# A change to a kernel

A Trainium2 kernel in raw Bass. Each change is traced through the code before it is run; then its result is given, and at the end why.

## The inputs

From the reference program:

~~~python
D_MODEL = 2048
BATCH = 1
SEQ = 256
DEPTH = 1
HEAD_DIM = 64
D_MIX = D_MODEL
N_MIX_HEADS = D_MIX // HEAD_DIM
N_CONV_GROUPS = N_MIX_HEADS // 4
N_FOX_HEADS = (N_MIX_HEADS - N_CONV_GROUPS) // 2
N_NSA_HEADS = N_MIX_HEADS - N_CONV_GROUPS - N_FOX_HEADS
NSA_GROUP = 4
N_NSA_KV = N_NSA_HEADS // NSA_GROUP
D_FOX = N_FOX_HEADS * HEAD_DIM
D_NSA = N_NSA_HEADS * HEAD_DIM
D_NSA_KV = N_NSA_KV * HEAD_DIM
D_CONV = N_CONV_GROUPS * HEAD_DIM
IN_SPLITS = (D_FOX, D_FOX, D_FOX, N_FOX_HEADS,
             D_NSA, D_NSA_KV, D_NSA_KV, D_NSA_KV, D_NSA_KV, D_NSA_KV, D_NSA_KV, 3 * N_NSA_HEADS,
             D_CONV, D_CONV)
D_IN = sum(IN_SPLITS)
D_FF = 4 * D_MODEL
Q_BLOCK = 128
CMP_LEN = 32
CMP_STRIDE = 16
SEL_LEN = 64
N_SEL = 16
WINDOW = 512
CONV_WIDTH = 31
N_BUCKETS = 32
MAX_DISTANCE = 128
EPS = 1e-6
NEG = -1e30
BIG = 1e9
kernel_name = "hybrid_fox_nsa_conformer_adaln_trunk"
_drawn_inputs = setup_inputs
def setup_inputs(seed: int = 0) -> dict:
    key = jax.random.key(seed)
    ks = jax.random.split(key, 24)
    n = jax.random.normal
    f32 = jnp.float32
    L, Dh = CMP_LEN, HEAD_DIM
    return {
        "x": n(ks[0], (BATCH, SEQ, D_MODEL), f32),
        "c": n(ks[1], (BATCH, D_MODEL), f32),
        "w_mod": n(ks[2], (DEPTH, D_MODEL, 6 * D_MODEL), f32) * (0.5 * D_MODEL ** -0.5),
        "b_mod": n(ks[3], (DEPTH, 6 * D_MODEL), f32) * 0.02,
        "norm1_g": 1.0 + 0.05 * n(ks[4], (DEPTH, D_MODEL), f32),
        "w_in": n(ks[5], (DEPTH, D_MODEL, D_IN), f32) * D_MODEL ** -0.5,
        "b_f": jax.random.uniform(ks[6], (DEPTH, N_FOX_HEADS), f32, 3.0, 6.0),
        "w_cmp_k": n(ks[7], (DEPTH, L, Dh, Dh), f32) * (L * Dh) ** -0.5,
        "w_cmp_v": n(ks[8], (DEPTH, L, Dh, Dh), f32) * (L * Dh) ** -0.5,
        "pos_cmp": n(ks[9], (DEPTH, L, Dh), f32) * 0.5,
        "conv_w": n(ks[10], (DEPTH, CONV_WIDTH, D_CONV), f32) * CONV_WIDTH ** -0.5,
        "conv_b": n(ks[11], (DEPTH, D_CONV), f32) * 0.02,
        "conv_ln_g": 1.0 + 0.05 * n(ks[12], (DEPTH, D_CONV), f32),
        "conv_ln_b": n(ks[13], (DEPTH, D_CONV), f32) * 0.02,
        "w_out": n(ks[14], (DEPTH, D_MIX, D_MODEL), f32) * D_MIX ** -0.5,
        "norm2_g": 1.0 + 0.05 * n(ks[15], (DEPTH, D_MODEL), f32),
        "w_mlp1": n(ks[16], (DEPTH, D_MODEL, D_FF), f32) * D_MODEL ** -0.5,
        "w_mlp2": n(ks[17], (DEPTH, D_FF, D_MODEL), f32) * D_FF ** -0.5,
        "rel_bias": n(ks[18], (N_BUCKETS, N_NSA_HEADS), f32) * 0.5,
        "final_g": 1.0 + 0.05 * n(ks[19], (D_MODEL,), f32),
    }
def setup_inputs(seed=0):
    import zlib
    import numpy as np
    out = dict(_drawn_inputs(seed))
    spreads = {}
    factors = {'norm1_g': 6.885,
     'b_f': 4.004,
     'conv_b': 29.718,
     'conv_ln_g': 24.863,
     'conv_ln_b': 62.929,
     'rel_bias': 2.702,
     'norm2_g': 4.973,
     'pos_cmp': 3.029}
    for name, (base, spread) in spreads.items():
        noise = np.random.default_rng([zlib.crc32(name.encode()), seed]).standard_normal(out[name].shape)
        drawn = base * np.exp(spread * noise) if base else spread * noise
        out[name] = __import__('jax').numpy.asarray(drawn.astype(out[name].dtype))
    for name, factor in factors.items():
        out[name] = (out[name] * factor).astype(out[name].dtype)
    return out
~~~

## The kernel

This version passes the check below. Parts that the changes do not touch are left out, as marked.

~~~python
import math
from contextlib import ExitStack
import numpy as np
import concourse.bass as bass
from concourse import mybir
P = 128
D = 2048
S = 256
TT = S // P
KT = D // P
FF = 4 * D
HD = 64
NFOX = 12
NNSA = 12
# ... lines 15 to 22 left out
GW = 512
# ... lines 24 to 28 left out
QUARTERS = 4
HALVES = 8
# ... lines 31 to 60 left out
G_OUT = N_IN
G_MLP = G_OUT + 4
# ... lines 63 to 71 left out
FOX_STEPS = NFOX + 1
# ... lines 73 to 79 left out
OUT_PAIR = (1, 0, 2, 3)
EARLY_PAIR = (None, None, 1, 0)
OUT_END = [last_half(i, range(8)) for i in range(4)]
EARLY_END = [last_half(i, range(3)) for i in range(4)]
LAST_OUT = IN_HALVES + OUT_HALVES - 1
BY_TILE = 4
RAW_B = (1, 2, 3)
PRE_ITEMS = 4
# ... lines 88 to 98 left out
NSA_TURN = NSA_SLOT + AHEAD
# ... lines 100 to 118 left out
def pairs(step):
    first, count, t = (0, NFOX, step) if step < FOX_STEPS else (NFOX, 2 * NNSA, step - FOX_STEPS)
# ... lines 121 to 145 left out
FIRST_UP += [(i, j) for j in range(4, 8) for i in range(4)]
UP_PAIR = (0, 1, 2, 3)
END_ORDER = (4, 5, 6, 7, 0, 1, 2, 3)
# ... lines 149 to 154 stand in the diff
def view(ap, dims, shift=0):
    return bass.AP(ap.tensor, ap.offset + shift, [list(ap.ap[0])] + [list(d) for d in dims])
def build(nc, x_d, c_d, wmod_d, bcol_d, bmod_d, n1_d, n2_d, fg_d, main_d, tail_d, bf_d, wck_d, wcv_d, pos_d,
          convw_d, convb_d, lng_d, lnb_d, rel_d, onehot_d, out_d):
# ... lines 159 to 164 stand in the diff
            return where.enter_context(nc.sbuf_tensor(name, shape, dt))
        def sem(name):
            return ctx.enter_context(nc.semaphore(name))
        raw = [sb(f"raw{i}", [P, 4 * GW]) for i in range(4)]
        w_hi = [sb(f"w_hi{i}", [P, 2 * GW], f32r) for i in range(4)]
# ... lines 170 to 175 stand in the diff
        tri = sb("tri", [P, P])
        causal = sb("causal", [P, S])
        neg_id = sb("neg_id", [P, NFOX])
# ... lines 179 to 216 left out
        def at(name, start, shape, dt=f32):
            return nc.alloc_sbuf_tensor_at(name, shape, dt, offset=arena_at + start)
        def in_hold(name, start, shape, dt=f32):
            return nc.alloc_sbuf_tensor_at(name, shape, dt, offset=hold_at + start)
        K = 1024
# ... lines 222 to 254 left out
        f_split = at("f_split", AT_XN + 20 * K, [P, 3 * P], f32r)
        fox_hi = at("fox_hi", 0, [P, 6, S], f32r)
        fox_lo = at("fox_lo", 6 * K, [P, 6, S], f32r)
# ... lines 258 to 263 stand in the diff
        xn2 = at("xn2", 48 * K, [P, TT, D])
        late = at("late", 48 * K, [P, 2, D])
        late_raw = [at(f"late_raw{i}", start, [P, D]) for i, start in enumerate((0, 8 * K, 32 * K, 40 * K))]
        h2_f = [at(f"h2_f{i}", 64 * K + 2 * K * i, [P, 2 * S]) for i in range(2)]
        upd = at("upd", 64 * K, [P, TT * GW])
        relu = at("relu", 64 * K, [P, 4 * S])
        u_hi = at("u_hi", 0, [P, KT, S], f32r)
# ... lines 271 to 276 stand in the diff
        rstd_b = in_hold("rstd_b", 30 * K, [P, S])
        p_cmp_t = z_t[:, 21:24, :]
        var_b, root_b, inv_b, newton_b = (conv_in[:, i, 0:S] for i in range(4))
        quad = [ctx.enter_context(nc.psum_tensor(f"quad{i}", [P, 4 * GW], f32)) for i in range(2)]
        pair = [quad[i // 2][:, i % 2 * 2 * GW:(i % 2 + 1) * 2 * GW] for i in range(4)]
# ... lines 282 to 293 left out
        raw_full = [sem(f"raw_full{i}") for i in range(4)]
        mod_full = [sem(f"mod_full{i}") for i in range(2)]
        late_full = [sem(f"late_full{i}") for i in range(4)]
        hi_done = sem("hi_done")
        lo_done = sem("lo_done")
        pe_half = sem("pe_half")
        evac_act = sem("evac_act")
        evac_dve = sem("evac_dve")
# ... lines 302 to 314 left out
        raw_ps = sem("raw_ps")
# ... lines 316 to 322 left out
        xn_ok = sem("xn_ok")
        xn_act = sem("xn_act")
        late_ok = sem("late_ok")
        last_sum = sem("last_sum")
# ... lines 327 to 336 left out
        u_ready = sem("u_ready")
# ... lines 338 to 383 left out
        up_used = sem("up_used")
        up_square = sem("up_square")
# ... lines 386 to 390 left out
        x2_sum = sem("x2_sum")
        fg_in = sem("fg_in")
        y_gain = sem("y_gain")
# ... lines 394 to 400 stand in the diff
            by_feature = bank[:, :].rearrange("p (k t) -> p k t", k=4)
            if g == CA:
                return [(conv_in[:, :, CONV_W - 1:], by_feature)]
            if g == CG:
                return [(conv_y[:, :, :], by_feature)]
            by_token = bank[:, :].rearrange("p (t n) -> p t n", t=TT)
# ... lines 407 to 435 left out
        def _(sp):
            def weights(g, q):
                sp.wait_ge(lo_done, (g - 1) * 8 + 2 * q + 2)
                sp.dma_start(raw[q][:, :], main_d[g * 4 + q, :, :]).then_inc(raw_full[q], 16)
            def modulation(m, slot):
                sp.wait_ge(mod_step, m)
                sp.dma_start(mod_raw[slot][:, :], wmod_d[m, :, :]).then_inc(mod_full[slot], 16)
            def late_modulation(j):
                if j >= LATE_SLOTS:
                    sp.wait_ge(mod_step, MOD_LATE + j - LATE_SLOTS + 2)
                dst, full, _ = late_buffer(j)
# ... lines 447 to 455 left out
            def early_modulation(m, steps):
                sp.wait_ge(mod_step, steps)
                dst, full, _ = mod_buffer(m)
# ... lines 459 to 473 left out
            def small_loads():
# ... lines 475 to 479 left out
                for dst, src in loads:
                    sp.dma_start(dst, src).then_inc(small_in, 16)
            def next_quarter(r):
                sp.wait_ge(lo_done, 2 * (r - 4) + 2)
                g, q = IN_QUARTERS[r] if r < N_IN_Q else (None, None)
                if g == TL:
                    sp.dma_start(raw[r % 4][:, 0:4 * TAIL], tail_d[q, :, :]).then_inc(raw_full[r % 4], 16)
                else:
                    sp.dma_start(raw[r % 4][:, :], main_d[r, :, :]).then_inc(raw_full[r % 4], 16)
# ... lines 489 to 491 left out
            for turn, (half, _) in enumerate(TURNS):
# ... lines 493 to 502 left out
                if turn == X2_TURN:
                    sp.wait_ge(mt_ps, 6)
                    for tt in range(TT):
                        sp.dma_start(x2[:, tt, 0:2 * GW], x_d[tt * P:(tt + 1) * P, 0:2 * GW]).then_inc(x2_in, 16)
                    late_modulation(3)
                if turn == NSA_TURN + 12:
                    sp.wait_ge(pe_half, max(EARLY_END[2:] + [last_half(i, range(3)) for i in range(2)]))
                    late_modulation(2)
            sp.wait_ge(x2_sum, 3)
            sp.wait_ge(pe_half, IN_HALVES + OUT_HALVES - 3)
            late_modulation(4)
            late_modulation(5)
            m = MOD_LATE + LATE_SLOTS
            def mlp_loads(q):
# ... lines 517 to 523 stand in the diff
                    weights(G_MLP + n // 8 + 1, n // 2 % 4)
                for _ in range(LATE_LOADS.get(n, 0)):
                    late_modulation(m - MOD_LATE)
                    m += 1
# ... lines 528 to 537 stand in the diff
                        sp.wait_ge(done, 2 * tt + n + 1)
                        cols = slice(*parts[n])
                        sp.dma_start(out_d[tt * P:(tt + 1) * P, cols], y_out[tt][:, cols]).then_inc(y_out_s, 16)
            sp.wait_ge(y_out_s, 8 * 16)
        @block.gpsimd
        def _(pool):
# ... lines 544 to 567 left out
            nc.gpsimd.memset(bias_p[:, :], NEG).then_inc(consts, 1)
            def compressed_zeros():
                pool.wait_ge(pe_half, IN_HALVES)
                pool.wait_ge(mt_ps, 3)
# ... lines 572 to 577 stand in the diff
                    for i in (2, 3):
                        pool.wait_ge(early_scaled, i - 1)
                        pool.dma_start(early[i - 2][:, :].rearrange("p (t n) -> p t n", t=TT),
                                       x_d[:, i * GW:(i + 1) * GW].rearrange("(t p) n -> p t n", p=P),
                                       accum_op=ALU.add).then_inc(early_x, 16)
                a = acc[1 - s]
                pool.wait_ge(mod_step, (1, MOD_G2 + 1)[s])
# ... lines 585 to 590 stand in the diff
            act.wait_ge(c_in, 16)
            A(c_tmp[:, :], c_col[:, :], ACT.Sigmoid).then_inc(c_sig, 1)
            def sqrt_table(n):
# ... lines 594 to 604 left out
            for n in range(2):
                act.wait_ge(c_ps, n + 1)
                cols = slice(n * (D // 2), (n + 1) * (D // 2))
                A(acc[0][:, cols], quad[0][:, cols], ACT.Copy).then_inc(c_row, 1)
# ... lines 609 to 611 left out
            def scale_x(half):
                act.wait_ge(rstd_ok, 1)
                cols = slice(half * (D // 2), (half + 1) * (D // 2))
                for tt in range(TT):
                    A(x_a[:, tt, cols], x_a[:, tt, cols], ACT.Copy, scale=rstd[:, tt:tt + 1]).then_inc(xn_ok, 1)
            def copy_x(b):
                act.wait_ge(xt_ps, b + 1)
                A(xn_t[:, 2 * b:2 * b + 2, :], aux[b % 2][:, :].rearrange("p (k t) -> p k t", k=2),
                  ACT.Copy).then_inc(xt_ok, 1)
            def weight_hi(g, j, width=GW, end=False):
                act.wait_ge(raw_full[j // 2], (g + 1) * 16)
                dst = end_hi[j - 4] if end else w_hi[j % 4]
# ... lines 624 to 629 stand in the diff
                act.wait_ge(col_ok, b + 1)
                act.wait_ge(xt_ok, b + 1)
                if b >= 2:
# ... lines 633 to 637 left out
                A(act_hi[:, 2 * b:2 * b + 2, :], h_f[b % 2][:, :].rearrange("p (k t) -> p k t", k=2), ACT.Copy)\
                    .then_inc(h_hi, 1)
            def bias_rows():
                act.wait_ge(consts, 1)
                act.wait_ge(bias_ps, 1)
                A(bias_p[:, P - 1:P - 1 + S], aux[3][0:NNSA, 0:S], ACT.Copy, scale=SCALE).then_inc(bias_row, 1)
                act.wait_ge(bias_row, 1)
                act.dma_start(bias_scratch[:, :], bias_p[:, :]).then_inc(bias_out, 16)
            def copy_result(u):
                act.wait_ge(pe_half, UNIT_END[u])
# ... lines 648 to 717 left out
            for turn, (half, step) in enumerate(TURNS):
# ... lines 719 to 735 left out
                if step is not None:
                    scored, transposed, _ = pairs(step)
# ... lines 738 to 768 left out
                if turn in (NSA_TURN - PRE_ITEMS + 1, NSA_TURN - PRE_ITEMS + 2):
                    part = turn - NSA_TURN + PRE_ITEMS - 1
# ... lines 771 to 822 left out
            def normalized(b):
# ... lines 824 to 826 left out
                else:
                    act.wait_ge(xt_ps, KT // 2 + b - KT // 4 + 1)
                    A(late_tile(b), aux[b % 2][:, :], ACT.Copy).then_inc(late_ok, 1)
            def first_relu(i):
                if i:
                    act.wait_ge(u_ready, i)
                A(relu[:, :], pair[UP_PAIR[i]][:, :], ACT.Relu).then_inc(up_used, 1)
            def copy_rest(q, i):
                act.wait_ge(u_ready, q * 4 + i)
                banks = quad[i % 2][:, :].rearrange("p (m h t) -> p m h t", m=4, h=2)
                A(relu[:, :].rearrange("p (k t) -> p k t", k=4), banks[:, :, 1, :], ACT.Copy).then_inc(up_copy, 1)
            def cast_up(q, i):
                act.wait_ge(up_square, q * 4 + (i - 3))
# ... lines 840 to 842 left out
            for n in range(4, 8 * HALVES):
# ... lines 844 to 849 left out
                for i in range(4):
                    if n == relu_half(i):
                        act.wait_ge(pe_half, G_MLP * 8 + 28 + i + 1)
                        first_relu(i)
                weight_hi(G_MLP + n // 8, n % 8)
            def mlp_quarter(q, final=False):
                for i in range(8):
                    g = q * 8 + (G_MLP + i)
                    for j in range(HALVES):
                        if j == 4 and 1 <= i <= 4:
                            act.wait_ge(pe_half, g * 8)
# ... lines 861 to 866 stand in the diff
                        if final and (i, j) == (5, 2):
                            act.wait_ge(pe_mod, 5)
                            for cg in range(4):
                                A(acc[0][:, cg * GW:(cg + 1) * GW], aux[cg][:, :], ACT.Copy)\
# ... lines 871 to 876 stand in the diff
                            squares(2, 2, SUMS - 1, mod_raw)
            with act.Fori(1, QUARTERS - 1) as q:
                mlp_quarter(q)
            mlp_quarter(QUARTERS - 1, final=True)
# ... lines 881 to 895 left out
        def _(pe):
            mm = nc.tensor.matmul
            def feature_rows(par, j, k, kk, begin, end):
                for m in range(4):
                    out = pair[par][:, m * S:(m + 1) * S]
                    cols = slice(kk * GW + m * P, kk * GW + (m + 1) * P)
                    hi, lo = w_hi[j % 4][:, cols], w_lo[j % 4][:, cols]
# ... lines 903 to 906 left out
            def merged_rows(par, j, k, kk, begin, end):
                for m in range(4):
                    out = quad[par][:, m * GW:(m + 1) * GW]
                    cols = slice(kk * GW + m * P, kk * GW + (m + 1) * P)
                    mm(out, w_hi[j % 4][:, cols], act_both[:, k, :, :].rearrange("p h t -> p (h t)"),
                       start=begin, stop=False, skip_group_check=True)
                    last = mm(out[:, 0:S], w_lo[j % 4][:, cols], act_hi[:, k, :], start=False, stop=end,
                              skip_group_check=True)
                return last
            def token_rows(par, j, k, kk, a_hi, a_lo, begin, end, width=GW, tiles=range(TT), weights=None):
                for tt in tiles:
                    out = pair[par][:, tt * GW:tt * GW + width]
                    cols = slice(kk * width, (kk + 1) * width)
# ... lines 920 to 928 stand in the diff
                    pe.wait_ge(lo_done, g * 8 + (j + 1))
                    for kk in range(2):
                        k = 2 * j + kk
                        last = merged_rows(par, j, k, kk, k == 0, k == KT - 1)
                    last.then_inc(pe_half, 1)
            def down_group(q, cg, gates=False):
                g = q * 8 + (G_MLP + 4 + cg)
                for j in range(HALVES):
                    if gates and j == 6:
                        pe.wait_ge(up_used, 4 * QUARTERS)
                        pe.wait_ge(mod_step, 6 * KT + 1)
                        rows(0, [aux[n][:, :] for n in range(4)])
                    pe.wait_ge(u_ready, q * 4 + (j // 2 + 1))
                    pe.wait_ge(lo_done, g * 8 + (j + 1))
# ... lines 943 to 948 stand in the diff
                for tt in range(TT):
                    for n, j in enumerate(END_ORDER):
                        if tt == 0:
                            pe.wait_ge(u_ready, (QUARTERS - 1) * 4 + (j // 2 + 1))
                            pe.wait_ge(lo_done, g * 8 + (n + 1))
                        weights = (w_hi[j], w_lo[j]) if j < 4 else (end_hi[j - 4], end_lo[j - 4])
# ... lines 955 to 959 left out
            def half_in(n):
                u, j = HALF_AT[n]
                g, q0, nq, at, opened, closed = UNITS[u]
                if j == 0 and opened and BEFORE[u] is not None:
                    if BEFORE[u] in COPIED:
                        pe.wait_ge(evac_act, COPIED.index(BEFORE[u]) + 1)
                    else:
                        pe.wait_ge(evac_add, ADDED.index(BEFORE[u]) + 1)
                pe.wait_ge(h_ready, 2 * q0 + j + 1)
                pe.wait_ge(lo_done, n + 1)
                for kk in range(2):
                    k = 4 * q0 + 2 * j + kk
                    begin = opened and j == kk == 0
                    end = closed and j == 2 * nq - 1 and kk == 1
# ... lines 974 to 977 left out
                last.then_inc(pe_half, 1)
# ... lines 979 to 989 left out
            def x_transposes(b):
                pe.wait_ge(xn_ok, TT if b < KT // 4 else 2 * TT)
# ... lines 992 to 1003 left out
            def half_out(n, tiles=range(TT)):
# ... lines 1005 to 1020 left out
                hi, lo = (fox_hi, fox_lo) if j < 3 else (nsa_hi, nsa_lo) if j < 6 else (conv_hi, conv_lo)
                for kk in range(2):
                    begin = kk == 0 and (j == 0 or i >= 2 and j == 6)
                    end = kk == 1 and n + 1 in (OUT_END[i], EARLY_END[i] if i >= 2 else None)
# ... lines 1025 to 1267 left out
            def first_half():
                pe.wait_ge(first_hi, 2 * TT)
                pe.wait_ge(lo_done, G_MLP * 8 + 1)
                for k in range(2):
                    for m in range(4):
                        out = pair[UP_PAIR[0]][:, m * S:(m + 1) * S]
                        cols = slice(k * GW + m * P, k * GW + (m + 1) * P)
                        mm(out, w_hi[0][:, cols], act_hi[:, k, :], start=k == 0 and m % 2 == 0, stop=False,
                           skip_group_check=True)
                        mm(out, w_lo[0][:, cols], act_hi[:, k, :], start=False, stop=False, skip_group_check=True)
                pe.wait_ge(h2_ready, 1)
                for k in range(2):
                    for m in range(4):
                        out = pair[UP_PAIR[0]][:, m * S:(m + 1) * S]
                        cols = slice(k * GW + m * P, k * GW + (m + 1) * P)
                        last = mm(out, w_hi[0][:, cols], act_lo[:, k, :], start=False, stop=False,
                                  skip_group_check=True)
                last.then_inc(pe_half, 1)
            def first_up():
# ... lines 1287 to 1290 left out
                pe.wait_ge(evac_dve, 4)
                first_half()
                for n, (i, j) in enumerate(FIRST_UP):
# ... lines 1294 to 1304 left out
                    pe.wait_ge(lo_done, G_MLP * 8 + n + 1)
                    for kk in range(2):
                        k = 2 * j + kk
                        last = feature_rows(UP_PAIR[i], n, k, kk, k == 0, k == KT - 1)
                    last.then_inc(pe_half, 1)
# ... lines 1310 to 1316 stand in the diff
            for cg in range(4):
                pe.wait_ge(up_used, cg + 1)
                down_group(0, cg)
# ... lines 1320 to 1327 stand in the diff
                if cg == 2:
                    pe.wait_ge(gate_row, 8)
                down_group(QUARTERS - 1, cg, cg == 0)
            last_down_group()
        @block.vector
        def _(dve):
# ... lines 1334 to 1336 left out
            def link(ins):
                ins.then_inc(dve_c, 1)
                chain[0] += 1
                dve.wait_ge(dve_c, chain[0])
            def weight_lo(g, j, width=GW, last=None):
                dve.wait_ge(hi_done, g * 8 + ((j if last is None else last) + 1))
                end = last is not None and j >= 4
                hi, lo = (end_hi[j - 4], end_lo[j - 4]) if end else (w_hi[j % 4], w_lo[j % 4])
                TTn(lo[:, 0:2 * width], block_half(raw, j, width), hi[:, 0:2 * width].bitcast(f32), ALU.subtract)\
                    .then_inc(lo_done, 1)
# ... lines 1347 to 1352 left out
            def modulation_row(m, k, gate, src, full, arrivals, first=False):
# ... lines 1354 to 1358 left out
                STT(out, src[:, :], c_act[:, bass.ds(k, 1)], out, ALU.mult, ALU.add).then_inc(mod_step, 1)
# ... lines 1360 to 1365 left out
            def scale_shift(first, count, done, gain, at):
# ... lines 1367 to 1369 left out
                STT(scale_h[:, at:at + count], view(m_sum[:, cols], [[2, count]], 1), 1.0, gain[:, at:at + count],
                    ALU.add, ALU.mult).then_inc(col_ok, 1)
# ... lines 1372 to 1458 left out
            def outputs(unit):
# ... lines 1460 to 1463 left out
                bank = view(o_bank, [[4 * HD, TT], [HD, 4], [1, HD]])
# ... lines 1465 to 1498 left out
            def mix_lo(n):
                dve.wait_ge(mt_hi, n + 1)
                hi, lo, k = (fox_hi, fox_lo, 2 * n) if n < 3 else (nsa_hi, nsa_lo, 2 * n - 6)
# ... lines 1502 to 1517 left out
            def last_residual(tt):
                cols = slice(3 * GW, 4 * GW)
                bank = bank3[OUT_PAIR[3]]
# ... lines 1521 to 1577 left out
            for turn, (half, step) in enumerate(TURNS):
# ... lines 1579 to 1585 left out
                if step is not None:
                    scored, _, summed = pairs(step)
# ... lines 1588 to 1621 left out
                if turn == F_SLOT + AHEAD:
# ... lines 1623 to 1627 left out
                    for base in (0, HD):
                        sums, rest = spare[base:base + NFOX, 0:3 * P], base + HD // 2
# ... lines 1630 to 1733 left out
            TS(xn2[:, 0, NORM_LATE], x2[:, 0, NORM_LATE], rstd[:, 0:1], None, ALU.mult).then_inc(xn_ok, 1)
            def first_square(i):
                tiles = slice(4 * i, 4 * i + 4)
                r3 = relu[:, :].rearrange("p (k t) -> p k t", k=4)
                dve.wait_ge(up_used, i + 1)
                TTn(relu[:, :], relu[:, :], relu[:, :], ALU.mult).then_inc(u_step, 1)
                dve.wait_ge(u_step, 2 * i + 1)
                v.tensor_copy(u_hi[:, tiles, :], r3).then_inc(u_step, 1)
                dve.wait_ge(u_step, 2 * i + 2)
                TTn(u_lo[:, tiles, :], r3, u_hi[:, tiles, :].bitcast(f32), ALU.subtract).then_inc(u_ready, 1)
            def up_sum(q, i):
# ... lines 1745 to 1747 left out
                TTn(r3, r3, banks[:, :, 0, :], ALU.add).then_inc(up_used, 1)
                dve.wait_ge(up_used, q * 4 + (i + 1))
                STT(relu[:, :], relu[:, :], 0.0, relu[:, :], ALU.max, ALU.mult).then_inc(up_square, 1)
            def up_rest(q, i):
                tiles = slice(4 * i, 4 * i + 4)
                dve.wait_ge(u_cast, q * 4 + (i - 3))
                TTn(u_lo[:, tiles, :], relu[:, :].rearrange("p (k t) -> p k t", k=4),
                    u_hi[:, tiles, :].bitcast(f32), ALU.subtract).then_inc(u_ready, 1)
            def down_sum(q, cg, first=False):
                cols = slice(cg * GW, (cg + 1) * GW)
                dve.wait_ge(pe_half, q * 64 + 8 * (G_MLP + 4 + cg + 1))
                if first:
                    v.tensor_copy(y[:, :, cols], bank3[cg]).then_inc(evac_dve, 1)
# ... lines 1761 to 1767 stand in the diff
                    cols = slice(cg * GW, (cg + 1) * GW)
                    link(TTn(y[:, :, cols], y[:, :, cols], view(acc[0][:, cols], [[0, TT], [1, GW]]), ALU.mult))
                    TTn(x2[:, :, cols], x2[:, :, cols], y[:, :, cols], ALU.add).then_inc(x2_sum, 1)
                    yield
# ... lines 1772 to 1777 stand in the diff
                TTn(x2[:, :, cols], x2[:, :, cols], upd3, ALU.add).then_inc(x2_sum, 1)
                dve.wait_ge(x2_sum, 8 + cg + 1)
                TTn(y[:, :, cols], x2[:, :, cols], view(acc[1][:, cols], [[0, TT], [1, GW]]), ALU.mult)\
# ... lines 1781 to 1802 stand in the diff
                            gate2_row(q, i)
            def gate2_row(q, i, first=False):
                modulation_row(q * 4 + (5 * KT + i), q * 4 + i, 1, mod_raw[i % 2], mod_full[i % 2],
                               q * 32 + 16 * (MOD_USES[MOD_LATE - 2] + 3 + i // 2 + 1), first)
# ... lines 1807 to 1809 left out
            for n in range(4, 8 * HALVES):
# ... lines 1811 to 1817 left out
                if n % 8 == 4 and n // 8 >= 5:
                    down_sum(0, n // 8 - 5, first=True)
                weight_lo(G_MLP + n // 8, n % 8)
                if n in LATE_MODS:
                    j = LATE_AHEAD + LATE_MODS.index(n)
                    modulation_column(MOD_LATE + j, *late_buffer(j))
                if n in LATE_SCALE:
                    at, count, done = LATE_SCALE[n]
# ... lines 1826 to 1835 stand in the diff
                dve.wait_ge(x2_sum, SUMS - 1)
                for n in range(2):
                    cols, bank = end_half(n), slice(n * (GW // 2), (n + 1) * (GW // 2))
                    link(TTn(upd3[:, tt, bank], bank3[3][:, tt, bank], acc[0][:, cols], ALU.mult))
                    TTn(x2[:, tt, cols], x2[:, tt, cols], upd3[:, tt, bank], ALU.add).then_inc(end_sum, 1)
                cols = slice(3 * GW, 4 * GW)
                dve.wait_ge(end_sum, 2 * tt + 2)
                TTn(y[:, tt, cols], x2[:, tt, cols], acc[1][:, cols], ALU.mult).then_inc(y_gain, 1)
            def last_rms(tt):
# ... lines 1845 to 1848 left out
                STT(mean_sq[:, at], ssq_end[:, tt, 1:2], 1.0 / D, part_ms[:, at], ALU.mult, ALU.add).then_inc(dve_ms, 1)
# ... lines 1850 to 1867 left out
def blocks(w):
    n = w.shape[1] // GW
    return w.reshape(4, 4, P, n, GW).transpose(3, 0, 2, 1, 4).reshape(n * 4, P, 4 * GW)
def by_partition(a, tiles):
    return np.ascontiguousarray(np.asarray(a).reshape(tiles, P).T)
def kernel(x, c, w_mod, b_mod, norm1_g, w_in, b_f, w_cmp_k, w_cmp_v, pos_cmp, conv_w, conv_b, conv_ln_g,
# ... lines 1874 to 1888 left out
    at = dict(zip(names, np.split(w_in, np.cumsum(sizes)[:-1], axis=1)))
# ... lines 1890 to 1895 left out
    w1, w2 = np.asarray(w_mlp1)[0], np.asarray(w_mlp2)[0]
    w_o = blocks(np.asarray(w_out)[0]).reshape(16, P, 2, 2 * GW).transpose(0, 2, 1, 3).reshape(32, P, 2 * GW)
    w_o = w_o[[8 * i + j for i, j in OUT_ITEMS]].reshape(16, 2, P, 2 * GW).transpose(0, 2, 1, 3).reshape(16, P, 4 * GW)
    w_i = np.stack([quarters[g][q] for g, q in IN_QUARTERS])
    w_i[:4] = w_i[:4].reshape(4, P, 2, 2 * GW).transpose(2, 0, 1, 3).reshape(4, 2, P, 2 * GW).transpose(0, 2, 1, 3)\
        .reshape(4, P, 4 * GW)
    stream = [w_i, w_o]
    first_up = blocks(w1[:, :D]).reshape(16, P, 2, 2 * GW).transpose(0, 2, 1, 3).reshape(32, P, 2 * GW)
# ... lines 1904 to 1910 stand in the diff
        "c": by_partition(c, KT),
        "w_mod": np.concatenate([w_h1, mod[:, g1].reshape(KT, P, D), w_h2, mod[:, g2].reshape(KT, P, D)]),
        "b_mod_cols": np.concatenate([b_h1, b_h2], axis=1),
# ... lines 1914 to 1916 left out
        "final_g": np.asarray(final_g).reshape(1, D),
        "w_main": np.concatenate(stream),
# ... lines 1919 to 1943 left out
~~~

## The check

Each version is built for the chip and then run in the instruction-level simulator with its race detector on. The run must end, and the outputs must be finite and agree with the reference within bounds. A version can fail by a data race, a semaphore race, a deadlock, NaN or inf, wrong values, a read of memory that it has not written, or a refusal by the build. The simulator fills memory that was never written with NaN and refuses most reads of bytes that still belong to an earlier tile.

## Change 1, to the kernel above

~~~diff
--- before.py
+++ after.py
@@ -149,6 +149,12 @@
 LATE_SCALE = {6: (8, 2, MOD_LATE + 4), 12: (10, 2, MOD_LATE + 8), 18: (12, 2, MOD_LATE + 12), 24: (14, 2, MOD_G2)}
 LATE_H = {13: 4, 17: 5, 21: 6, 26: 7}
 G2_ROW_AT = (42, 47, 53, 59)
+HW = GW // 2
+SPLIT_HALVES = (1, 3, 5)
+N_SPLIT = len(SPLIT_HALVES)
+SPLIT_QUARTERS = range(1, QUARTERS - 1)
+def split_of(cg, j):
+    return cg * N_SPLIT + SPLIT_HALVES.index(j)
 def relu_half(i):
     return 32 + 2 * i
 H_AT = {12: 2, 20: 3, 27: 4, 33: 5, 39: 6, 45: 7}
@@ -159,6 +165,7 @@
     f32, f32r = mybir.dt.float32, mybir.dt.float32r
     ALU, ACT, AX = mybir.AluOpType, mybir.ActivationFunctionType, mybir.AxisListType
     bias_scratch = nc.dram_tensor("bias_scratch", (NNSA, BPAD), f32, kind="Internal").ap()
+    x2_scratch = nc.dram_tensor("x2_scratch", (P, TT * D), f32, kind="Internal").ap()
     ctx = ExitStack()
     with ctx:
         def sb(name, shape, dt=f32, where=ctx):
@@ -170,6 +177,7 @@
         w_lo = [sb(f"w_lo{i}", [P, 2 * GW], f32r) for i in range(4)]
         mod_raw = [sb(f"mod_raw{i}", [P, D]) for i in range(2)]
         acc = [sb(f"acc{i}", [P, D]) for i in range(2)]
+        acc_at, mod_at = nc.sbuf_base - 4 * D, nc.sbuf_base - 16 * D
         ident = sb("ident", [P, P])
         ones = sb("ones", [P, P])
         ones_conv = sb("ones_conv", [P, P])
@@ -258,6 +266,7 @@
         conv_hi = at("conv_hi", 38 * K, [P, CT, S], f32r)
         conv_lo = in_hold("conv_lo", 28 * K, [P, CT, S], f32r)
         early = [at("early2", 32 * K, [P, TT * GW]), sb("early3", [P, TT * GW])]
+        early_at = nc.sbuf_base - 4 * TT * GW
         p_cmp = at("p_cmp", AT_XN, [P, TT, NNSA, 32])
         s_cmp = at("s_cmp", AT_XN + 3 * K, [P, TT, NNSA, 16])
         x2 = at("x2", 16 * K, [P, TT, D])
@@ -271,6 +280,15 @@
         u_lo = at("u_lo", 32 * K, [P, KT, S], f32r)
         y = at("y", 48 * K, [P, TT, D])
         y_out = [raw[i] for i in range(2)]
+        def split_parts(name, starts, width):
+            sums = [nc.alloc_sbuf_tensor_at(f"{name}_sum{i}", [P, width], f32, offset=start + 4 * width)
+                    for i, start in enumerate(starts)]
+            hi, lo = ([nc.alloc_sbuf_tensor_at(f"{name}_{part}{i}", [P, width], f32r, offset=start + 4 * width * n)
+                       for i, start in enumerate(starts)] for n, part in enumerate(("hi", "lo")))
+            return sums, hi, lo
+        shared = at("shared", 16 * K, [P, 4, 2 * GW])
+        t_sum, t_hi, t_lo = split_parts("t", [mod_at + 4 * D * i for i in range(2)], 2 * GW)
+        s_sum, s_hi, s_lo = split_parts("s", [early_at, acc_at, acc_at + 8 * GW], GW)
         end_hi = [in_hold(f"end_hi{i}", 4 * K * i, [P, 2 * GW], f32r) for i in range(4)]
         end_lo = [in_hold(f"end_lo{i}", 16 * K + 4 * K * i, [P, 2 * GW], f32r) for i in range(4)]
         x_r = {b: in_hold(f"x_r{b}", (22 + 2 * b) * K, [P, 2 * S]) for b in RAW_B}
@@ -394,7 +412,21 @@
         y_ok = sem("y_ok")
         y_ok_act = sem("y_ok_act")
         y_out_s = sem("y_out_s")
+        x2_saved = sem("x2_saved")
+        x2_back = sem("x2_back")
+        shared_zero = sem("shared_zero")
+        shared_used = sem("shared_used")
+        shared_sum = sem("shared_sum")
+        s_made = sem("s_made")
+        s_cast = sem("s_cast")
+        s_split = sem("s_split")
+        t_step = sem("t_step")
+        t_made = sem("t_made")
+        t_cast = sem("t_cast")
+        t_done = sem("t_done")
         N_SMALL = 7
+        def half_end(q, i, j):
+            return (q * 8 + (G_MLP + i)) * 8 + (j + 1)
         def block_half(tensor, j, width):
             return tensor[(j // 2) % 4][:, (j % 2) * 2 * width:(j % 2 + 1) * 2 * width]
         def results_of(g, bank):
@@ -517,7 +549,13 @@
                 for i in range(8):
                     for r in range(4):
                         weights(q * 8 + (G_MLP + i), r)
-                        if i < 4 and r == 1:
+                        if q == QUARTERS - 1 and (i, r) == (3, 3):
+                            sp.wait_ge(shared_used, 1)
+                            sp.dma_start(x2[:, :, :].rearrange("p t n -> p (t n)"), x2_scratch[:, :])\
+                                .then_inc(x2_back, 16)
+                        if i < 4 and r == 3:
+                            if i < 2:
+                                sp.wait_ge(pe_half, half_end(q, -1, SPLIT_HALVES[-1]))
                             modulation(q * 4 + (5 * KT + i), i % 2)
             for n in range(8 * HALVES):
                 if n % 2 and n // 2 + 4 < 4 * HALVES:
@@ -528,10 +566,15 @@
                 if n in (25, 26) + G2_ROW_AT[0:2]:
                     modulation(m, m % 2)
                     m += 1
-            sp.wait_ge(evac_dve, 4)
+                if n == 20:
+                    sp.wait_ge(x2_sum, 4)
+                    sp.wait_ge(last_sum, 1)
+                    sp.dma_start(x2_scratch[:, :], x2[:, :, :].rearrange("p t n -> p (t n)")).then_inc(x2_saved, 16)
+            for q in SPLIT_QUARTERS:
+                mlp_loads(q)
+            sp.wait_ge(pe_half, half_end(QUARTERS - 1, -1, SPLIT_HALVES[-1]))
             sp.dma_start(acc[1][:, :], fg_d.to_broadcast([P, D])).then_inc(fg_in, 16)
-            with sp.Fori(1, QUARTERS) as q:
-                mlp_loads(q)
+            mlp_loads(QUARTERS - 1)
             for tt in range(TT):
                 for n in range(2):
                     for parts, done in ((DVE_PARTS, y_ok), (ACT_PARTS, y_ok_act)):
@@ -572,6 +615,12 @@
                 for dst, value in ((k_cmp[:, :, :], 0.0), (v_cmp_t[:, :, :], 0.0), (v_cmp[:, :, :], 0.0),
                                    (s_cmp[:, :, :, :], NEG), (p_cmp[:, :, :, 16:32], 0.0)):
                     nc.gpsimd.memset(dst, value).then_inc(zeros, 1)
+            def shared_zeros():
+                pool.wait_ge(x2_saved, 16)
+                pool.wait_ge(xn_ok, 2 * TT + 1)
+                pool.wait_ge(xn_act, 1)
+                pool.wait_ge(raw_ps, len(RAW_B))
+                nc.gpsimd.memset(shared[:, :, :], 0.0).then_inc(shared_zero, 1)
             for s in range(2):
                 if s:
                     compressed_zeros()
@@ -585,6 +634,8 @@
                 nc.gpsimd.memset(a[:, :], 0.0).then_inc(acc_zero, 1)
                 pool.wait_ge(acc_zero, s + 1)
                 pool.dma_start(a[0:1, :], bmod_d[s:s + 1, :]).then_inc(acc_init[s], 16)
+                if s:
+                    shared_zeros()
         @block.scalar
         def _(act):
             A = nc.scalar.activation
@@ -624,6 +675,18 @@
                 if not end and not (isinstance(g, int) and g == 0 and j < 4):
                     act.wait_ge(pe_half, g * 8 + j - 3)
                 A(dst[:, 0:2 * width], block_half(raw, j, width), ACT.Copy).then_inc(hi_done, 1)
+            def split_hi(q, i, j):
+                g = q * 8 + (G_MLP + i)
+                act.wait_ge(raw_full[j // 2], (g + 1) * 16)
+                act.wait_ge(pe_half, g * 8 + j - 3)
+                A(w_hi[j % 4][:, HW:4 * HW], block_half(raw, j, GW)[:, HW:4 * HW], ACT.Copy).then_inc(hi_done, 1)
+            def combined_hi(q, i, j):
+                n = split_of(i - 4, j)
+                act.wait_ge(t_made, q * 4 * N_SPLIT + (n + 1 - 4 * N_SPLIT))
+                A(t_hi[n % 2][:, :], t_sum[n % 2][:, :], ACT.Copy).then_inc(t_cast, 1)
+            def sums_hi(q, i):
+                act.wait_ge(s_made, q * N_SPLIT + (i + 1 - N_SPLIT))
+                A(s_hi[i][:, :], s_sum[i][:, :], ACT.Copy).then_inc(s_cast, 1)
             def weight_hi_in(n):
                 weight_hi(n // 8, n % 8, TAIL if n < IN_HALVES and UNITS[HALF_AT[n][0]][0] == TL else GW)
             def scale_shift(b):
@@ -861,6 +924,8 @@
                             copy_rest(q, i - 1)
                         if j == 6 and 1 <= i <= 4:
                             cast_up(q, i - 1)
+                        if j == 7 and 1 <= i <= N_SPLIT and not final:
+                            sums_hi(q, i - 1)
                         if final and (i, j) in ((6, 3), (6, 7)):
                             n = ((6, 3), (6, 7)).index((i, j))
                             squares(2, n, SUMS - 3 + n, mod_raw)
@@ -871,6 +936,9 @@
                                     .then_inc(gate_row, 1)
                         if final and i == 7:
                             weight_hi(g, END_ORDER[j], end=END_ORDER[j] >= 4)
+                        elif i >= 4 and j in SPLIT_HALVES and not final:
+                            split_hi(q, i, j)
+                            combined_hi(q, i, j)
                         else:
                             weight_hi(g, j)
                         if final and (i, j) == (7, 7):
@@ -920,9 +988,9 @@
                     hi, lo = weights if weights else (w_hi[j % 4], w_lo[j % 4])
                     hi, lo = hi[:, cols], lo[:, cols]
                     t_hi, t_lo = a_hi[:, k, tt * P:(tt + 1) * P], a_lo[:, k, tt * P:(tt + 1) * P]
-                    mm(out, t_hi, hi, start=begin, stop=False)
-                    mm(out, t_hi, lo, start=False, stop=False)
-                    last = mm(out, t_lo, hi, start=False, stop=end)
+                    mm(out, t_hi, hi, start=begin, stop=False, skip_group_check=True)
+                    mm(out, t_hi, lo, start=False, stop=False, skip_group_check=True)
+                    last = mm(out, t_lo, hi, start=False, stop=end, skip_group_check=True)
                 return last
             def up_group(g, par):
                 for j in range(HALVES):
@@ -943,6 +1011,44 @@
                     for kk in range(2):
                         k = 2 * j + kk
                         last = token_rows(cg, j, k, kk, u_hi, u_lo, k == 0, k == KT - 1)
+                    last.then_inc(pe_half, 1)
+            def split_half(q, cg, j):
+                n = split_of(cg, j)
+                first, last = j == SPLIT_HALVES[0], j == SPLIT_HALVES[-1]
+                bank = quad[cg % 2]
+                plain, mixed = ([bank[:, (4 * h + m) * HW:(4 * h + m + 1) * HW] for m in range(4)] for h in range(2))
+                b11, b21, b22 = ((w_hi[j % 4][:, m * HW:(m + 1) * HW], w_lo[j % 4][:, m * HW:(m + 1) * HW])
+                                 for m in range(1, 4))
+                t1, t3, t2, t4 = ((t_hi[n % 2][:, m * HW:(m + 1) * HW], t_lo[n % 2][:, m * HW:(m + 1) * HW])
+                                  for m in range(4))
+                a11, a12, a22 = ((u_hi[:, 2 * j + k, tt * P:(tt + 1) * P], u_lo[:, 2 * j + k, tt * P:(tt + 1) * P])
+                                 for tt, k in ((0, 0), (0, 1), (1, 1)))
+                s1, s3, s2, s4 = ((s_hi[j // 2][:, m * P:(m + 1) * P], s_lo[j // 2][:, m * P:(m + 1) * P])
+                                  for m in range(4))
+                def product(out, a, b, begin=False):
+                    mm(out, a[0], b[0], start=begin, stop=False, skip_group_check=True)
+                    mm(out, a[0], b[1], start=False, stop=False, skip_group_check=True)
+                    return mm(out, a[1], b[0], start=False, stop=last, skip_group_check=True)
+                pe.wait_ge(s_split, q * N_SPLIT + (j // 2 + 1 - N_SPLIT))
+                product(mixed[0], a11, b11, first)
+                product(plain[0], a12, b21)
+                product(plain[1], s4, b22)
+                pe.wait_ge(t_done, q * 4 * N_SPLIT + (n + 1 - 4 * N_SPLIT))
+                product(mixed[1], s2, t2)
+                product(mixed[2], s1, t1, first)
+                product(mixed[3], s3, t3)
+                return product(plain[2], a22, t4)
+            def split_group(q, cg):
+                g = q * 8 + (G_MLP + 4 + cg)
+                for j in range(HALVES):
+                    pe.wait_ge(u_ready, q * 4 + (j // 2 + 1))
+                    pe.wait_ge(lo_done, g * 8 + (j + 1))
+                    if j in SPLIT_HALVES:
+                        last = split_half(q, cg, j)
+                    else:
+                        for kk in range(2):
+                            k = 2 * j + kk
+                            last = token_rows(2 * (cg % 2), j, k, kk, u_hi, u_lo, k == 0, k == KT - 1)
                     last.then_inc(pe_half, 1)
             def last_down_group():
                 g = N_GROUPS - 1
@@ -1310,7 +1416,7 @@
             def mlp_up(q):
                 with pe.Fori(0, 2) as i:
                     for par in range(2):
-                        pe.wait_ge(evac_dve, q * 4 + (2 + 2 * par))
+                        pe.wait_ge(evac_dve, q * 4 + (3 + par))
                         pe.wait_ge(up_used, q * 4 + i * 2 + (par - 1))
                         up_group(q * 8 + i * 2 + (G_MLP + par), par)
             first_up()
@@ -1320,8 +1426,11 @@
             with pe.Fori(1, QUARTERS - 1) as q:
                 mlp_up(q)
                 for cg in range(4):
-                    pe.wait_ge(up_used, q * 4 + (3 + cg // 2))
-                    down_group(q, cg)
+                    if cg < 2:
+                        pe.wait_ge(up_used, q * 4 + (3 + cg))
+                    else:
+                        pe.wait_ge(evac_dve, q * 4 + (4 + cg - 1))
+                    split_group(q, cg)
             mlp_up(QUARTERS - 1)
             for cg in range(3):
                 pe.wait_ge(up_used, (QUARTERS - 1) * 4 + (3 + cg // 2))
@@ -1761,7 +1870,73 @@
                 else:
                     dve.wait_ge(evac_dve, q * 4 + (cg + 1))
                     TTn(y[:, :, cols], y[:, :, cols], bank3[cg], ALU.add).then_inc(evac_dve, 1)
+            def split_sum(q, cg):
+                cols = slice(cg * GW, (cg + 1) * GW)
+                bank = quad[cg % 2]
+                dve.wait_ge(pe_half, half_end(q, 4 + cg, HALVES - 1))
+                dve.wait_ge(shared_zero, 1)
+                dve.wait_ge(evac_dve, q * 4 + (cg + 1))
+                TTn(shared[:, cg, :], shared[:, cg, :], bank[:, 2 * GW:4 * GW], ALU.add).then_inc(shared_sum, 1)
+                TTn(y[:, :, cols], y[:, :, cols], bank[:, 0:2 * GW].rearrange("p (t n) -> p t n", t=TT), ALU.add)\
+                    .then_inc(evac_dve, 1)
+            def token_sums(q, i):
+                dve.wait_ge(up_square, q * 4 + (i - 3))
+                r4 = relu[:, :].rearrange("p (k t) -> p k t", k=4)
+                a11, a21, a12, a22 = (r4[:, 2 + k, tt * P:(tt + 1) * P] for k, tt in ((0, 0), (0, 1), (1, 0), (1, 1)))
+                s1, s3, s2, s4 = (s_sum[i][:, m * P:(m + 1) * P] for m in range(4))
+                link(TTn(s1, a21, a22, ALU.add))
+                TTn(s3, a11, a21, ALU.subtract)
+                link(TTn(s2, s1, a11, ALU.subtract))
+                TTn(s4, a12, s2, ALU.subtract).then_inc(s_made, 1)
+            def sums_lo(q, i):
+                dve.wait_ge(s_cast, q * N_SPLIT + (i + 1 - N_SPLIT))
+                TTn(s_lo[i][:, :], s_sum[i][:, :], s_hi[i][:, :].bitcast(f32), ALU.subtract).then_inc(s_split, 1)
+            def weight_sums(q, i, j):
+                n = split_of(i - 4, j)
+                g = q * 8 + (G_MLP + i)
+                dve.wait_ge(raw_full[j // 2], (g + 1) * 16)
+                if j < SPLIT_HALVES[2]:
+                    if i > 4:
+                        dve.wait_ge(pe_half, half_end(q, i - 1, j + 2))
+                else:
+                    dve.wait_ge(pe_half, half_end(q, i, SPLIT_HALVES[0]))
+                half = block_half(raw, j, GW)
+                t1, t3, t2, t4 = (t_sum[n % 2][:, m * HW:(m + 1) * HW] for m in range(4))
+                link(TTn(view(t_sum[n % 2][:, :], [[HW, 2], [1, HW]]), view(half, [[3 * HW, 2], [1, HW]]),
+                         view(half, [[-HW, 2], [1, HW]], HW), ALU.subtract))
+                link(TTn(t2, half[:, 3 * HW:4 * HW], t1, ALU.subtract))
+                TTn(t4, half[:, 2 * HW:3 * HW], t2, ALU.subtract).then_inc(t_made, 1)
+            def split_lo(q, i, j):
+                n = split_of(i - 4, j)
+                g = q * 8 + (G_MLP + i)
+                dve.wait_ge(hi_done, g * 8 + (j + 1))
+                TTn(w_lo[j % 4][:, HW:4 * HW], block_half(raw, j, GW)[:, HW:4 * HW],
+                    w_hi[j % 4][:, HW:4 * HW].bitcast(f32), ALU.subtract).then_inc(lo_done, 1)
+                dve.wait_ge(t_cast, q * 4 * N_SPLIT + (n + 1 - 4 * N_SPLIT))
+                TTn(t_lo[n % 2][:, :], t_sum[n % 2][:, :], t_hi[n % 2][:, :].bitcast(f32), ALU.subtract).then_inc(t_done, 1)
+            def shared_sums():
+                parts = shared[:, :, :].rearrange("p g (m n) -> p g m n", m=4)
+                m1, m6, m5, m7 = (parts[:, :, m, :] for m in range(4))
+                y4 = y[:, :, :].rearrange("p t (g n) -> p t g n", g=4)
+                dve.wait_ge(shared_sum, 4 * len(SPLIT_QUARTERS))
+                dve.wait_ge(evac_dve, 4 * QUARTERS + 4)
+                link(TTn(m6, m6, m1, ALU.add))
+                yield
+                link(TTn(m7, m7, m6, ALU.add))
+                yield
+                link(TTn(y4[:, 0, :, :], y4[:, 0, :, :], shared[:, :, 0:GW], ALU.add))
+                yield
+                y5 = y4.rearrange("p t g (h n) -> p t g h n", h=2)
+                link(TTn(y5[:, 1, :, :, :], y5[:, 1, :, :, :], view(shared[:, :, :], [[2 * GW, 4], [0, 2], [1, HW]], 3 * HW),
+                         ALU.add))
+                yield
+                last = y5[:, :, :, 1, :]
+                TTn(last, last, view(shared[:, :, :], [[0, TT], [2 * GW, 4], [1, HW]], 2 * HW), ALU.add)\
+                    .then_inc(shared_used, 1)
+                dve.wait_ge(shared_used, 1)
+                yield
             def gate_y():
+                dve.wait_ge(x2_back, 16)
                 dve.wait_ge(gate_row, 8)
                 dve.wait_ge(evac_dve, 4 + 4 * (QUARTERS - 1))
                 for cg in range(4):
@@ -1772,6 +1947,7 @@
             def down_last(cg):
                 cols = slice(cg * GW, (cg + 1) * GW)
                 done = 4 * QUARTERS + cg + 1
+                dve.wait_ge(fg_in, 16)
                 dve.wait_ge(pe_half, 8 * (N_GROUPS - 4 + cg + 1))
                 gated(bank3[cg], acc[0], cols, 8 + cg)
                 dve.wait_ge(evac_dve, done)
@@ -1781,22 +1957,39 @@
                     .then_inc(y_gain, 1)
             def mlp_quarter(q, final=False):
                 gating = gate_y()
+                sharing = shared_sums()
                 for i in range(8):
                     for j in range(HALVES):
+                        split = not final and i >= 4 and j in SPLIT_HALVES
+                        if not final and i >= 4 and j + 1 in SPLIT_HALVES[0:2]:
+                            weight_sums(q, i, j + 1)
+                        if split and j == SPLIT_HALVES[2]:
+                            weight_sums(q, i, j)
+                        if final and (i, j) in ((0, 6), (1, 2), (1, 4), (2, 2), (2, 4)):
+                            next(sharing)
                         if final and (i, j) in ((6, 0), (6, 4), (7, 6)):
                             down_last(((6, 0), (6, 4), (7, 6)).index((i, j)))
                         if j == 4 and i >= 5 and not final:
-                            down_sum(q, i - 5)
+                            split_sum(q, i - 5)
                         if j == 4 and i == 0:
-                            down_sum(q - 1, 3, isinstance(q, int) and q == 1)
+                            if q == 1:
+                                down_sum(0, 3, True)
+                            else:
+                                split_sum(q - 1, 3)
                         if j == 5 and 1 <= i <= 4:
                             up_sum(q, i - 1)
+                        if j == 6 and 1 <= i <= N_SPLIT and not final:
+                            token_sums(q, i - 1)
                         if j == 6 and 1 <= i <= 4:
                             up_rest(q, i - 1)
+                        if j == 7 and 1 <= i <= N_SPLIT and not final:
+                            sums_lo(q, i - 1)
                         if final and (i, j) in ((5, 4), (5, 5), (5, 6), (5, 7)):
                             next(gating)
                         if final and i == 7:
                             weight_lo(N_GROUPS - 1, END_ORDER[j], last=j)
+                        elif split:
+                            split_lo(q, i, j)
                         else:
                             weight_lo(q * 8 + (G_MLP + i), j)
                         if i < 4 and j == 3:
@@ -1826,10 +2019,8 @@
                     scale_shift(KT + at, count, done, n2, at)
                 if n in G2_ROW_AT:
                     gate2_row(0, G2_ROW_AT.index(n), n == G2_ROW_AT[0])
-            mlp_quarter(1)
-            with dve.Fori(2, QUARTERS - 1) as q:
+            for q in SPLIT_QUARTERS:
                 mlp_quarter(q)
-            dve.wait_ge(fg_in, 16)
             mlp_quarter(QUARTERS - 1, final=True)
             def last_rows(tt):
                 dve.wait_ge(end_tile, tt + 1)
@@ -1904,7 +2095,13 @@
     first_up = first_up[[8 * i + j for i, j in FIRST_UP]].reshape(16, 2, P, 2 * GW).transpose(0, 2, 1, 3)
     stream += [first_up.reshape(16, P, 4 * GW), blocks(w2[:D])]
     for q in range(1, QUARTERS):
-        stream += [blocks(w1[:, q * D:(q + 1) * D]), blocks(w2[q * D:(q + 1) * D])]
+        down = blocks(w2[q * D:(q + 1) * D])
+        if q in SPLIT_QUARTERS:
+            down = down.reshape(4, 8 // 2, P, 2, 4, HW)
+            for j in SPLIT_HALVES:
+                down[:, j // 2, :, j % 2] = down[:, j // 2, :, j % 2][:, :, [1, 0, 2, 3]]
+            down = down.reshape(16, P, 4 * GW)
+        stream += [blocks(w1[:, q * D:(q + 1) * D]), down]
     w_cmp = [np.asarray(w)[0].reshape(2, CMP_STRIDE, HD, HD).transpose(0, 2, 1, 3) for w in (w_cmp_k, w_cmp_v)]
     host = {
         "x": np.asarray(x).reshape(S, D),
~~~

### Trace

**Step 1. Hunks in order.**
- Constants: `HW` = 256, `SPLIT_HALVES` (1, 3, 5), `SPLIT_QUARTERS` = 1, 2; `split_of` gives n = 0..11.
- New DRAM `x2_scratch`; addresses `acc_at`, `mod_at`, `early_at`.
- `shared` over x2 (arena 16K); `t_*` over `mod_raw`; `s_*` over `early3` and `acc[1]`.
- Twelve semaphores; `half_end`.
- SP: modulation moves to r == 3, x2 is saved at n == 20 and restored in the last quarter, the `fg_d` load moves later.
- Pool: `shared_zeros`.
- ACT: `split_hi`, `combined_hi`, `sums_hi`.
- PE: `skip_group_check`, `split_half`, `split_group`, new waits in `mlp_up`.
- DVE: `split_sum`, `token_sums`, `weight_sums`, `split_lo`, `shared_sums`, new schedule.
- Host: column blocks of split halves permuted to [1, 0, 2, 3].

**Step 2. Is the algebra right?** After the permutation a half holds b12, b11, b21, b22. `weight_sums` makes t1 = b12−b11, t3 = b22−b12 (the −HW step starting at HW), t2 = b22−t1, t4 = b21−t2. `token_sums` reads `r4[:, 2 + k]`, that is tile 4i+2 = 2j for j = 2i+1, and makes s1 = a21+a22, s3 = a11−a21, s2 = s1−a11, s4 = a12−s2. The seven products are Winograd's. `plain` takes a12·b21, s4·b22, a22·t4; `mixed` takes m1, m6, m5, m7, the order that `shared_sums` unpacks. The values are consistent.

**Step 3. Do the accumulation flags clear a neighbour?** `mixed[0]` and `mixed[1]` share one bank, `mixed[2]` and `mixed[3]` the next. Only `mixed[0]` and `mixed[2]` take `first`, at j = 1, and each is issued before its bank partner. By the Trainium skill's PSUM page the partner then finds its bits clear and overwrites. The plain banks are begun by `token_rows` at j = 0, k == 0, ahead of the products at j = 1. No partial sum is lost.

**Step 4. Do the `t` slots collide?** Each is 8 KiB: hi at the start, sum and lo together at +4 KiB. Writing n reuses n−2. For n = 3 (i = 5, j = 1), `half_end(q, i - 1, j + 2)` names group 4, j = 3, which is n = 1. For n = 4 (j = 3) it names j = 5, n = 2. For j = 5, `half_end(q, i, SPLIT_HALVES[0])` names j = 1, two earlier. For n = 0 and 1 the former content is a modulation row that DVE itself read at i = 2, 3. The next quarter's modulation DMA waits on `half_end(q, -1, SPLIT_HALVES[-1])`, after n = 11. Ordered.

**Step 5. Do the `s` parts collide?** In q = 1 they are first written at i = 1..3, after the output groups used `early3` and `acc[1]` as printed. In q = 2 the first write is at i = 1, j = 6, after `split_sum(1, 3)` at i = 0, j = 4 has waited for the whole last group of q = 1. The `fg_d` load waits for q = 2's group 7, j = 5, the last use of `s_hi[2]`. s3 has no increment of its own, but DVE is strict FIFO and s4 carries `s_made`. Ordered.

**Step 6. Raw weights.** `weight_sums` waits `raw_full[j // 2]` and precedes `split_lo`, whose `lo_done` releases the buffer to SP. Its reads are finished before the reload.

**Step 7. PSUM handover: what is the count of `evac_dve`?** In the earlier code `first_up` waits 4 and `down_sum(1, 0)` waits q*4+cg+1 = 5, the increment of `down_sum(0, 0)`. So four increments precede the MLP. Then q = 0 brings it to 8, q = 1 to 12, q = 2 to 16. `mlp_up(2)` for par 0 waits 11, split group cg = 2 of q = 1, the last on quad 0; par 1 waits 12. Inside q = 1, cg = 2 waits 9, cg = 0's evacuation; cg = 3 waits 10. Each guards the right quad.

**Step 8. Can q = 1 and 2 stall?** ACT's `combined_hi` at j = 1 needs `t_made`, which DVE gives at its j = 0 turn. `weight_sums(q, i, 5)` needs PE's j = 1, whose `lo_done` and `t_done` were issued at DVE's j = 1. `split_sum(q, 0)` at i = 5, j = 4 needs PE group 4, all of whose weights are split; it raises `evac_dve` to q*4+5 before group 6 needs it. `sums_hi` and `sums_lo` meet at j = 7 after `token_sums` at j = 6. No cycle.

**Step 9. x2 saved and zeroed.** Pool waits `x2_saved` 16, `xn_ok`, `xn_act`, `raw_ps`, then clears; `split_sum` waits `shared_zero`. Whether `xn_ok` 2·TT+1 names the last DVE reader rests partly on left-out lines.

**Step 10. Final quarter, `shared_sums`.** The first `next(sharing)` is at (i, j) = (0, 6). It runs
`dve.wait_ge(shared_sum, 4 * len(SPLIT_QUARTERS))`, which is 8: three in q = 1, four in q = 2, and `split_sum(2, 3)` at final (0, 4). Met.
Next comes `dve.wait_ge(evac_dve, 4 * QUARTERS + 4)`, which is 20. Step 7 gives 16 here, `split_sum(2, 3)` being the sixteenth increment. Where would 17 to 20 come from? In the final quarter `split_sum` and `down_sum` do not run after i = 0 (`j == 4 and i >= 5 and not final`). The next consumer is `gate_y` at (5, 4), waiting `4 + 4 * (QUARTERS - 1)` = 16. `down_last` starts at (6, 0), with `done = 4 * QUARTERS + cg + 1`, so 17 is its first value. These come later on the same DVE queue that is blocked.

**Step 11. Could the starting count be 8 instead of 4?** Then the passing code's `mlp_up(1)` wait of 6 would not guard quad 0 against `down_sum(0, 0)`, and `down_last`'s wait of 17 would not order its own gated result. All the printed waits agree on 4, and 16 before the last quarter. No printed line from another engine increments `evac_dve`. The wait of 20 is short by four.

**Step 12. Consequence.** DVE stops at final (0, 6), before `weight_lo` for that half. `lo_done` stalls, so PE cannot take group 0's j = 6, ACT runs out of free `w_hi` slots, and SP waits on `lo_done` for later weights. `shared_used` never rises, so the x2 restore is never issued.

**Step 13. Weighing.** Buffer reuse, PSUM flags and algebra hold on the printed lines; the x2 clear is the only other place with an unseen part. The self-wait on 20 holds on every schedule. Forecast: the run stops with DVE waiting for its own later increments, a deadlock.

Verdict before the run: it deadlocks (chance of passing: 4 in 100).

### Result

The version deadlocked.

~~~text
DeadlockException: Deadlock detected!
simulate(): machine quiescent with 39 timeline(s) still parked — deadlock:
  core 0 I-10881: parked on SemWait { wait: SyncWait { sync_type: semaphore, id: 133, ant_name: Some("evac_dve"), wait_mode: sem_ge_imm, wait_value: Some(20), wait_reg: None }, receive_overhead_ns: 7 }
  core 0 I-11154: parked on SemWait { wait: SyncWait { sync_type: semaphore, id: 96, ant_name: Some("barrier_Pool_Activation_PE_DVE_SP_gather"), wait_mode: sem_ge_imm, wait_value: Some(4), wait_reg: None }, receive_overhead_ns: 8 }
  core 0 I-2480: parked on SemWait { wait: SyncWait { sync_type: semaphore, id: 131, ant_name: Some("pe_half"), wait_mode: sem_ge_imm, wait_value: Some(319), wait_reg: None }, receive_overhead_ns: 8 }
  core 0 I-667: parked on SemWait { wait: SyncWait { sync_type: semaphore, id: 130, ant_name: Some("lo_done"), wait_mode: sem_ge_imm, wait_value: Some(320), wait_reg: None }, receive_overhead_ns: 0 }
  core 0 I-8318: parked on SemWait { wait: SyncWait { sync_type: semaphore, id: 130, ant_name: Some("lo_done"), wait_mode: sem_ge_reg, wait_value: None, wait_reg: Some("PE_tmp_8315") }, receive_overhead_ns: 29 }
[cut]
~~~

## Trying a fix

Step 10 found this fault: I-10881 is parked on `evac_dve` 20, the wait in `shared_sums`, and steps 7 and 11 count 16 increments there. The `pe_half` 319 and `lo_done` 320 waits follow from it. The repair can name the sixteenth increment, `4 * QUARTERS`.

~~~diff
--- before.py
+++ after.py
@@ -1920,5 +1920,5 @@
                 y4 = y[:, :, :].rearrange("p t (g n) -> p t g n", g=4)
                 dve.wait_ge(shared_sum, 4 * len(SPLIT_QUARTERS))
-                dve.wait_ge(evac_dve, 4 * QUARTERS + 4)
+                dve.wait_ge(evac_dve, 4 * QUARTERS)
                 link(TTn(m6, m6, m1, ALU.add))
                 yield
~~~

The sixteenth increment belongs to `split_sum(2, 3)`, issued by DVE at (0, 4), so the wait at (0, 6) ends and still covers every earlier write of `y`. The five `next(sharing)` calls then reach `shared_used` before SP needs it at (3, 3), and `gate_y` finds its 16. The remaining risk is in code not yet run: the combination of the shared sums, the restore of `x2`, and the numerical bounds. On the printed lines these agree, so a pass is likely. Chance of passing: 87 in 100.

The patched version passed the check.

The run confirms that 16 is reached and that the last quarter ends with correct outputs, so the combined sums and the `x2` restore hold in the simulator; the patched version was not run on a chip. The patch cures the fault: the wait still covers every write of `y` from quarters 0 to 2. It gives up no overlap and no part of the change, and the printed code shows no other place to mend.

## Why change 1 failed

A wait can be met only by increments that are not queued behind it on its own engine. The rule comes from the code and the message. Before the change the lines were safe because `gate_y` asked for just the increments of the earlier quarters, and each later wait in `down_last` follows the call of `gated`, which by these counts raises `evac_dve` (its body is left out). A chip would hang too by the same counts (not run).

The trace in hindsight. Steps 7, 10 and 11 decided it, and they hold. Step 13 overlooks step 5 when it calls the x2 clear the only other place with an unseen part: step 9 rested partly on left-out lines, and so did step 5 for the earlier users of `early3` and `acc[1]`. The patched version passes with those lines unchanged, which settles both doubts for the simulator only. The trace named no second fault, and the run showed none.

To carry over. When a step that waits is added or moved ahead of work that increments the same semaphore on its own engine, recount that semaphore at that place: the wait may ask only for increments issued earlier on that queue, or by another engine that can reach them without anything queued behind the wait.
